# A change to a kernel

A Trainium2 kernel in Tile for eight cores. Each change is traced through the code before it is run; then its result is given, and at the end why.

## The inputs

From the reference program:

~~~python
D_MODEL = 1024
BATCH = 1
SEQ = 512
DEPTH = 2
CTX_LEN = 256
GRID_W = 64
MIX_WIDTH = D_MODEL
GLA_HEADS = 4
GLA_DV = MIX_WIDTH // 2 // GLA_HEADS
GLA_DK = GLA_DV // 2
GLA_RANK = 16
GLA_TAU = 16.0
GLA_CHUNK = 64
GLA_K_W = GLA_HEADS * GLA_DK
GLA_V_W = GLA_HEADS * GLA_DV
FOURIER_GROUPS = 4
FOURIER_WIDTH = MIX_WIDTH // 4
CONV_GROUPS = 4
CONV_WIDTH = MIX_WIDTH - GLA_V_W - FOURIER_WIDTH
CONV_K = 3
FFN_HIDDEN = -(-8 * D_MODEL // (3 * 256)) * 256
RMS_EPS = 1e-6
N_MOD = 6
STATE_COLS = GLA_K_W + GLA_V_W + 2 * GLA_RANK
IN_COLS = STATE_COLS + GLA_K_W + GLA_V_W + FOURIER_WIDTH + 3 * CONV_WIDTH
STATE_SPLITS = [GLA_K_W, GLA_K_W + GLA_V_W, GLA_K_W + GLA_V_W + GLA_RANK]
kernel_name = "hybrid_gla_fourier_conv_dit_block"
_drawn_inputs = setup_float32
def setup_float32(seed: int = 0) -> dict:
    key = jax.random.key(0)
    ks = jax.random.split(key, 24)
    f32 = jnp.float32
    D = D_MODEL
    def nrm(k, shape, scale):
        return jax.random.normal(k, shape, f32) * scale
    def gain(k, shape):
        return 1.0 + 0.05 * jax.random.normal(k, shape, f32)
    return {
        "x": nrm(ks[0], (BATCH, SEQ, D), 1.0),
        "c": nrm(ks[1], (BATCH, D), 1.0),
        "ctx": nrm(ks[2], (BATCH, CTX_LEN, D), 1.0),
        "c_ctx": nrm(ks[3], (D,), 1.0),
        "w_mod": nrm(ks[4], (DEPTH, D, N_MOD * D), 0.5 * D ** -0.5),
        "b_mod": nrm(ks[5], (DEPTH, N_MOD * D), 0.02),
        "g_mix_pre": gain(ks[6], (DEPTH, D)),
        "g_mix_post": gain(ks[7], (DEPTH, D)),
        "g_ffn_pre": gain(ks[8], (DEPTH, D)),
        "g_ffn_post": gain(ks[9], (DEPTH, D)),
        "w_in": nrm(ks[10], (DEPTH, D, IN_COLS), D ** -0.5),
        "w_dec_f": nrm(ks[11], (DEPTH, GLA_RANK, GLA_K_W), GLA_RANK ** -0.5),
        "b_dec_f": nrm(ks[12], (DEPTH, GLA_K_W), 0.1),
        "w_dec_b": nrm(ks[13], (DEPTH, GLA_RANK, GLA_K_W), GLA_RANK ** -0.5),
        "b_dec_b": nrm(ks[14], (DEPTH, GLA_K_W), 0.1),
        "gla_norm_w": gain(ks[15], (DEPTH, GLA_V_W)),
        "conv_w": nrm(ks[16], (DEPTH, CONV_K, CONV_WIDTH), CONV_K ** -0.5),
        "conv_b": nrm(ks[17], (DEPTH, CONV_WIDTH), 0.02),
        "w_out": nrm(ks[18], (DEPTH, MIX_WIDTH, D), MIX_WIDTH ** -0.5),
        "w_ffn_in": nrm(ks[19], (DEPTH, D, 2 * FFN_HIDDEN), D ** -0.5),
        "w_ffn_out": nrm(ks[20], (DEPTH, FFN_HIDDEN, D), FFN_HIDDEN ** -0.5),
    }
def setup_float32(seed=0):
    import zlib
    import numpy as np
    out = dict(_drawn_inputs(seed))
    spreads = {}
    factors = {'ctx': 2.79,
     'c_ctx': 4.06,
     'g_mix_post': 3.214,
     'g_ffn_post': 3.18,
     'b_dec_f': 4.914,
     'b_dec_b': 4.862,
     'gla_norm_w': 5.357,
     'conv_b': 8.0}
    for name, (base, spread) in spreads.items():
        noise = np.random.default_rng([zlib.crc32(name.encode()), seed]).standard_normal(out[name].shape)
        drawn = base * np.exp(spread * noise) if base else spread * noise
        out[name] = __import__('jax').numpy.asarray(drawn.astype(out[name].dtype))
    for name, factor in factors.items():
        out[name] = (out[name] * factor).astype(out[name].dtype)
    return out
def setup_inputs():
    return {k: jnp.asarray(v).astype(jnp.bfloat16) for k, v in setup_float32(0).items()}
~~~

## The kernel

This version passes the check below. Parts that the changes do not touch are left out, as marked.

~~~python
import math
import numpy as np
import ml_dtypes
import concourse.bass as bass
from concourse import mybir
from concourse.kernels.custom_comms.mesh import tile_mesh_einops_device
DT = mybir.dt
BF = DT.bfloat16
F32 = DT.float32
AF = mybir.ActivationFunctionType
OP = mybir.AluOpType
GROUPS = [list(range(8))]
ALL = ("core_a", "core_b", "hbm")
HEAD = ("core_a", "core_b")
EPS = 1e-6
KT = 8
NS = 22
# ... lines 18 to 28 left out
def _consts():
    p = np.arange(128)
    j, i = p[:, None], p[None, :]
    same = (j // 64) == (i // 64)
# ... lines 33 to 40 stand in the diff
    parts["cum_f"] = same * (jc <= ic) * s
    parts["cum_b"] = same * (jc >= ic) * s
    parts["rem_f"] = same * (jc > ic) * s
    parts["rem_b"] = same * (jc < ic) * s
    parts["msk_f"] = same * (jc <= ic) * 1.0
    parts["msk_b"] = same * (jc >= ic) * 1.0
# ... lines 47 to 51 left out
    for nm, fn in (("dftc", np.cos), ("dfts", lambda a: -np.sin(a))):
# ... lines 53 to 58 left out
        parts[nm] = m.reshape(128, 512)
# ... lines 60 to 71 left out
def _pos():
    n, dim, gw = 512, 1024, 64
# ... lines 74 to 82 left out
def kernel(tc, ins, outs):
    nc = tc.nc
    out = outs[0]
    cst_np, coff = _consts()
    cst_d = nc.inline_tensor(cst_np, name="cst_tab")
    dft_d = nc.inline_tensor(_dft512(), name="dft_tab")
    pos_d = nc.inline_tensor(_pos(), name="pos_tab")
    V, S, T, G = nc.vector, nc.scalar, nc.tensor, nc.gpsimd
    def dma(o, i):
        nc.sync.dma_start(out=o, in_=i)
    with tc.sbuf_pool(name="sb", bufs=1) as sb, tc.sbuf_pool(name="wk", bufs=1) as wk, tc.psum_pool(
        name="ps", bufs=8
    ) as psp:
# ... lines 96 to 116 stand in the diff
        rows2 = sb.tile([112, 128], BF, name="rows2")
        nc.scalar.dma_start(out=rows2[96:104, :], in_=ins["c"][0, :].rearrange("(k p) -> k p", p=128))
        nc.scalar.dma_start(out=rows2[104:112, :], in_=ins["c_ctx"][:].rearrange("(k p) -> k p", p=128))
        nc.scalar.dma_start(out=rows2[0:96, :], in_=ins["b_mod"][:, :].rearrange("l (q p) -> (l q) p", p=128))
        load_mod1(0)
        xt = sb.tile([96, 1024], BF, name="xt", tag="xt")
        nc.scalar.dma_start(out=xt[0:64, :], in_=ins["x"][0, :, :])
# ... lines 124 to 137 left out
        wA = [sb.tile([128, KT, 160], BF, name=f"wA{l}") for l in range(2)]
        wQ = [sb.tile([128, KT, 64], BF, name=f"wQ{l}") for l in range(2)]
        wC = [sb.tile([128, KT, 128], BF, name=f"wC{l}") for l in range(2)]
        wRt = sb.tile([128, KT, 512], BF, name="wR")
        wR = [wRt, wRt]
        wKQ = [sb.tile([128, 2, KT, 2, 64], BF, name=f"wKQ{l}") for l in range(2)]
        wOt = sb.tile([128, KT, 1024], BF, name="wO", tag="wO")
        wO = [wOt, wOt]
        wFt = sb.tile([128, KT, 704], BF, name="wF")
        wF = [wFt, wFt]
        w2t = sb.tile([128, NS, 1024], BF, name="w2")
# ... lines 149 to 203 stand in the diff
            for i, (b, n) in enumerate(FB):
                for h in range(2):
                    tdma(
                        wF[l][:, :, 352 * h + 128 * i : 352 * h + 128 * i + n],
                        w[l, :, bass.ds(2816 * h + b + pid * n, n)].rearrange("(k p) c -> p k c", p=128),
                    )
        def load_ffn2(l):
            w = ins["w_ffn_out"]
# ... lines 212 to 226 stand in the diff
        par2 = sb.tile([128, 112], F32, name="par2")
        V.tensor_copy(par2[:], rp2[:])
        e0 = sb.tile([128, 16], F32, name="e0")
        S.activation(e0[:], par2[:, 96:112], AF.Tanh, scale=0.5)
        V.tensor_scalar(e0[:], e0[:], 0.5, 0.5, OP.mult, OP.add)
        sc = sb.tile([128, 2, KT], BF, name="sc")
        V.tensor_mul(sc[:].rearrange("p a k -> p (a k)"), e0[:], par2[:, 96:112])
        par = sb.tile([128, 72], F32, name="par")
        def small_params():
# ... lines 236 to 241 stand in the diff
        xtp = ps([128, KT, 96], BF)
        for k in range(KT):
            T.transpose(xtp[:, k, :], xt[:, 128 * k : 128 * k + 128], ident[0:96, 0:96])
        for nm in ("c", "x"):
            st = streams[nm]
            tl = st["tl"]
            res = sb.tile([128, KT, tl], F32, name=f"res_{nm}")
            if nm == "x":
                V.tensor_add(res[:], xtp[:, :, 0:64], pos[:])
            else:
# ... lines 252 to 267 stand in the diff
            w, nq, r0 = ((wm1, 2, 0), (wm2, 4, 16))[part]
            mp = ps([128, nq, 2])
            for q in range(nq):
                for k in range(KT):
                    T.matmul(
                        mp[:, q, :],
                        w[l][:, k, 128 * q : 128 * q + 128],
                        sc[:, :, k],
                        start=(k == 0),
                        stop=(k == KT - 1),
                    )
            ml = sb.tile([128, nq * 2], F32, name=f"ml{l}{part}")
            V.tensor_copy(ml[:], mp[:].rearrange("p q c -> p (q c)"))
            mg = sb.tile([128, 8, nq * 2], F32, name=f"mg{l}{part}")
            tile_mesh_einops_device(
                tc, mg[:], ml[:], repeat="R p f -> S p R f", replica_groups=GROUPS, stream="m"
# ... lines 284 to 295 stand in the diff
            for si in range(2):
                if what == "pre":
                    A = sb.tile([128, KT], F32, name=f"cA{l}{si}{sub}")
                    gpre = par[:, 32 * sub + 8 * l : 32 * sub + 8 * l + 8]
                    V.scalar_tensor_tensor(A[:], m[:, b + 8 : b + 16, si], 1.0, gpre, OP.add, OP.mult)
                    coef[l][si, sub, "A"] = A[:]
                    coef[l][si, sub, "B"] = m[:, b : b + 8, si]
                else:
                    Gt = sb.tile([128, KT], F32, name=f"cG{l}{si}{sub}")
                    gpost = par[:, 16 + 32 * sub + 8 * l : 16 + 32 * sub + 8 * l + 8]
                    V.tensor_mul(Gt[:], m[:, b + 16 : b + 24, si], gpost)
                    coef[l][si, sub, "G"] = Gt[:]
        def bk(ap, tl):
# ... lines 309 to 367 stand in the diff
            def hk(k):
                return H[:, k, :, :]
            vt = wk.tile([128, nt, 64], BF, name=f"vt_{nm}")
# ... lines 371 to 411 stand in the diff
                for d, nmd in enumerate(("rem_f", "rem_b")):
# ... lines 413 to 465 stand in the diff
                        p_[:],
                        wKQ[l][:, wi, k, :, :].rearrange("p d c -> p (d c)"),
                        hk(k),
# ... lines 469 to 480 stand in the diff
                        T.matmul(
                            gm[64 * d : 64 * d + 64, 128 * m : 128 * m + 128],
                            lg[:, m, 64 * d : 64 * d + 64],
                            C(f"{nmm}_{dn}"),
                            start=True,
                            stop=True,
                        )
                for sc_ in scales:
# ... lines 489 to 497 stand in the diff
                for m in range(nt):
                    cs = slice(128 * m, 128 * m + 128)
                    T.matmul(
                        sp[:, m, :],
                        kn[64 * d : 64 * d + 64, cs],
                        qp[64 * d : 64 * d + 64, cs],
                        start=True,
                        stop=True,
                    )
# ... lines 507 to 516 stand in the diff
                T.matmul(op_[:, cs], vt[:, m, :], Ps[1][:, m, :], start=False, stop=False)
# ... lines 518 to 542 stand in the diff
            V.scalar_tensor_tensor(
# ... lines 544 to 561 stand in the diff
            h = st["h"]
            rp_ = ps([128, 4, tl])
            for a in range(4):
                for k in range(KT):
                    T.matmul(
                        rp_[:, a, :],
                        wR[l][:, k, a : 512 : 4],
                        h[:, k, :],
                        start=(k == 0),
                        stop=(k == KT - 1),
# ... lines 572 to 582 stand in the diff
            fp = ps([128, 2, tl])
            for j in range(2):
                n = 0
                for a, dn in enumerate(("dftc", "dfts")):
                    for b in range(2):
                        T.matmul(
# ... lines 589 to 595 left out
            yf = wk.tile([128, 2, tl], BF, name=f"yf_{nm}")
            V.tensor_copy(yf[:], fp[:])
# ... lines 598 to 620 stand in the diff
            for i, M in enumerate((128, 128, 96)):
# ... lines 622 to 634 stand in the diff
                hp = sb.tile([M, 8, tl], BF, name=f"hp{i}_{nm}")
                V.scalar_tensor_tensor(
                    hp[:].rearrange("p S t -> p (S t)"), pa[:], 0.5, e[:], OP.mult, OP.mult
# ... lines 638 to 678 stand in the diff
        load_r(1)
        y = mix_out(c, 0)
# ... lines 681 to 694 stand in the diff
        y = ffn_out(c, 0)
# ... lines 696 to 722 stand in the diff
~~~

## The check

Each version is built for the chip and then run in the instruction-level simulator with its race detector on. The run must end, and the outputs must be finite and agree with the reference within bounds. A version can fail by a data race, a semaphore race, a deadlock, NaN or inf, wrong values, a read of memory that it has not written, or a refusal by the build. The simulator fills memory that was never written with NaN and refuses most reads of bytes that still belong to an earlier tile. Tile gives a tile its slot at its first write; tiles of one tag take their slots in the order in which the code first writes them, while other ready work may be reordered; a deadlock over slots is found when the kernel is built.

## Change 1, to the kernel above

~~~diff
--- before.py
+++ after.py
@@ -33,8 +33,13 @@
     jc, ic = j % 64, i % 64
     parts = {}
     parts["ident"] = np.eye(128)
-    parts["ones"] = np.ones((128, 128))
-    parts["blk32"] = ((j // 32) == (i // 32)).astype(float)
+    parts["ones"] = np.full((128, 128), 1.0 / 1024)
+    parts["blk32"] = ((j // 32) == (i // 32)) / 128.0
+    e = np.zeros((128, 128))
+    e[0] = np.asarray(EPS, ml_dtypes.bfloat16).astype(float)
+    e[1] = EPS - e[0]
+    parts["eps"] = e
+    parts["one"] = np.ones((128, 64))
     s = -1.0 / 16.0
     parts["mid_f"] = same * ((jc <= ic) * 1.0 - (jc <= 31)) * s
     parts["mid_b"] = same * ((jc >= ic) * 1.0 - (jc >= 32)) * s
@@ -96,21 +101,45 @@
         def ps(shape, dtype=F32):
             return psp.tile(shape, dtype, name="pst", tag="ps")
         NCST = cst_np.shape[1]
+        NC0 = coff["mid_f"][0]
         cst = sb.tile([128, NCST], BF, name="cst")
-        dma(cst[:], cst_d[:, :])
+        dma(cst[:, 0:NC0], cst_d[:, 0:NC0])
         def C(nm):
             o, w = coff[nm]
             return cst[:, o : o + w]
         pid = nc.sync.partition_id()
         wm1 = [sb.tile([128, KT, 256], BF, name="wm1", tag="wm1"), None]
         wm2 = [sb.tile([128, KT, 512], BF, name="wm2", tag="wm2"), None]
+        hist, gates = [], []
+        def after(d, i, why):
+            tc.add_manual_dep(
+                d.ins,
+                i.ins.name,
+                mybir.DependencyInfo(mybir.DependencyClass.Sync, mybir.DependencyReason.DATA),
+                reason=why,
+            )
+        def gate(i):
+            gates.append(i)
+        def tdma(o, i, depth=3):
+            d = nc.sync.dma_start(out=o, in_=i)
+            if len(hist) >= depth:
+                after(d, hist[-depth], "bound the weight loads in flight")
+            while gates:
+                after(d, gates.pop(), "keep the weight loads behind the exchanges")
+            hist.append(d)
         def load_mod1(l):
-            dma(wm1[l][:], ins["w_mod"][l, :, bass.ds(pid * 256, 256)].rearrange("(k p) c -> p k c", p=128))
+            for h in range(2):
+                tdma(
+                    wm1[l][:, 4 * h : 4 * h + 4, :],
+                    ins["w_mod"][l, 512 * h : 512 * h + 512, bass.ds(pid * 256, 256)].rearrange(
+                        "(k p) c -> p k c", p=128
+                    ),
+                )
         def load_mod2(l):
-            for h in range(2):
-                dma(
-                    wm2[l][:, 4 * h : 4 * h + 4, :],
-                    ins["w_mod"][l, 512 * h : 512 * h + 512, bass.ds(2048 + pid * 512, 512)].rearrange(
+            for h in range(4):
+                tdma(
+                    wm2[l][:, 2 * h : 2 * h + 2, :],
+                    ins["w_mod"][l, 256 * h : 256 * h + 256, bass.ds(2048 + pid * 512, 512)].rearrange(
                         "(k p) c -> p k c", p=128
                     ),
                 )
@@ -149,55 +178,48 @@
         w2 = [w2t, w2t]
         wdec = [sb.tile([33, 128], BF, name=f"wdec{l}") for l in range(2)]
         dft = sb.tile([128, 2, 4, 512], BF, name="dft")
-        hist = []
-        def tdma(o, i, depth=4):
-            d = nc.sync.dma_start(out=o, in_=i)
-            if len(hist) >= depth:
-                tc.add_manual_dep(
-                    d.ins,
-                    hist[-depth].ins.name,
-                    mybir.DependencyInfo(mybir.DependencyClass.Sync, mybir.DependencyReason.DATA),
-                    reason="bound the weight loads in flight",
-                )
-            hist.append(d)
         def load_in(l):
             w = ins["w_in"]
             hd = pid // 2
             def src(o, n):
                 return w[l, :, bass.ds(o, n)].rearrange("(k p) c -> p k c", p=128)
             V.memset(wdec[l][0:32, :], 0.0)
-            dma(wC[l][:, :, 32:64], w[l, :, 768:800].rearrange("(k p) c -> p k c", p=128))
+            tdma(wC[l][:, :, 32:64], w[l, :, 768:800].rearrange("(k p) c -> p k c", p=128))
             G.dma_start(out=wdec[l][0:16, 0:64], in_=ins["w_dec_f"][l, :, :])
             G.dma_start(out=wdec[l][16:32, 64:128], in_=ins["w_dec_b"][l, :, :])
             G.dma_start(out=wdec[l][32:33, 0:64], in_=ins["b_dec_f"][l : l + 1, :])
             G.dma_start(out=wdec[l][32:33, 64:128], in_=ins["b_dec_b"][l : l + 1, :])
-            dma(wC[l][:, :, 0:32], src(1824 + pid * 32, 32))
-            dma(wC[l][:, :, 64:96], src(2080 + pid * 32, 32))
-            dma(wC[l][:, :, 96:128], src(2336 + pid * 32, 32))
-            dma(wA[l][:, :, 0:64], src(256 + pid * 64, 64))
-            dma(wA[l][:, :, 64:128], src(hd * 64, 64))
-            dma(wA[l][:, :, 128:160], src(1568 + pid * 32, 32))
-            dma(wQ[l][:, :, :], src(800 + hd * 64, 64))
+            tdma(wC[l][:, :, 0:32], src(1824 + pid * 32, 32))
+            tdma(wC[l][:, :, 64:96], src(2080 + pid * 32, 32))
+            tdma(wC[l][:, :, 96:128], src(2336 + pid * 32, 32))
+            tdma(wA[l][:, :, 0:64], src(256 + pid * 64, 64))
+            tdma(wA[l][:, :, 64:128], src(hd * 64, 64))
+            tdma(wA[l][:, :, 128:160], src(1568 + pid * 32, 32))
+            tdma(wQ[l][:, :, :], src(800 + hd * 64, 64))
+        def dup_kq(l):
             for d in range(2):
                 V.tensor_copy(wKQ[l][:, 0, :, d, :], wA[l][:, :, 64:128])
                 V.tensor_copy(wKQ[l][:, 1, :, d, :], wQ[l][:, :, :])
         def load_r(l):
-            for hh in range(2):
+            for hh in range(4):
                 tdma(
-                    wR[l][:, 4 * hh : 4 * hh + 4, :],
-                    ins["w_in"][l, 512 * hh : 512 * hh + 512, 1056:1568].rearrange("(k p) c -> p k c", p=128),
+                    wR[l][:, 2 * hh : 2 * hh + 2, :],
+                    ins["w_in"][l, 256 * hh : 256 * hh + 256, 1056:1568].rearrange("(k p) c -> p k c", p=128),
                 )
         def load_dft():
             dd = dft_d[:, :].rearrange("p (a k n) -> p a k n", a=2, k=4)
             for a in range(2):
-                tdma(dft[:, a, :, :], dd[:, a, :, :])
+                for h in range(2):
+                    tdma(dft[:, a, 2 * h : 2 * h + 2, :], dd[:, a, 2 * h : 2 * h + 2, :])
         def load_out(l):
             w = ins["w_out"]
-            tdma(wO[l][:, 6:8, :], w[l, 768:1024, :].rearrange("(q a) n -> q a n", a=2))
-            tdma(wO[l][:, 4:6, :], w[l, 512:768, :].rearrange("(j p) n -> p j n", p=128))
+            for h in range(2):
+                hs = slice(512 * h, 512 * h + 512)
+                tdma(wO[l][:, 6:8, hs], w[l, 768:1024, hs].rearrange("(q a) n -> q a n", a=2))
+                tdma(wO[l][:, 4:6, hs], w[l, 512:768, hs].rearrange("(j p) n -> p j n", p=128))
             g = w[l, 0:512, :].rearrange("(q a) n -> q a n", a=4)
-            for h in range(2):
-                tdma(wO[l][:, 2 * h : 2 * h + 2, :], g[:, 2 * h : 2 * h + 2, :])
+            for a in range(4):
+                tdma(wO[l][:, a, :], g[:, a, :])
         FB = ((0, 128), (1024, 128), (2048, 96))
         def load_ffn(l):
             w = ins["w_ffn_in"]
@@ -212,15 +234,10 @@
             for i, (b, n) in enumerate(FB):
                 na_ = n // 16
                 sv = w[l, b : b + 8 * n, :].rearrange("(q a) n -> q a n", a=na_)
-                for a in range(0, na_, 2):
-                    tdma(w2[l][:, 8 * i + a : 8 * i + a + 2, :], sv[:, a : a + 2, :])
+                for a in range(na_):
+                    tdma(w2[l][:, 8 * i + a, :], sv[:, a, :])
         load_in(0)
-        load_mod2(0)
-        load_dft()
-        load_r(0)
-        load_out(0)
-        load_ffn(0)
-        load_ffn2(0)
+        dma(cst[:, NC0:NCST], cst_d[:, NC0:NCST])
         ident = C("ident")
         rp2 = ps([128, 112], BF)
         T.transpose(rp2[:], rows2[:], ident[0:112, 0:112])
@@ -236,6 +253,7 @@
             rp = ps([128, 72], BF)
             T.transpose(rp[:], rows[:], ident[0:72, 0:72])
             V.tensor_copy(par[:], rp[:])
+            V.tensor_scalar(par[:, 0:64], par[:, 0:64], 0.375, None, OP.mult)
         streams = {}
         for nm, tl in (("c", 32), ("x", 64)):
             streams[nm] = dict(nm=nm, tl=tl, T=8 * tl, nt=tl // 16, nch=tl // 8, si=1 if nm == "c" else 0)
@@ -252,16 +270,16 @@
                 V.tensor_copy(res[:], xtp[:, :, 64:96])
             st["res"] = res
             nt = st["nt"]
-            st["vblk"] = sb.tile([128, nt, 128], BF, name=f"vblk_{nm}")
-            G.memset(st["vblk"][:], 0.0)
             st["lra"] = sb.tile([33, 8 * tl], BF, name=f"lra_{nm}")
             V.memset(st["lra"][32:33, :], 1.0)
             ns = st["nch"] + (1 if nm == "c" else 0)
             st["ns"] = ns
+            st["vblk"] = sb.tile([128, st["nt"], 128], BF, name=f"vblk_{nm}")
+            G.memset(st["vblk"][:], 0.0)
             st["d0"] = sb.tile([128, 64, ns], F32, name=f"d0_{nm}")
-            st["d1"] = sb.tile([128, 64, ns], F32, name=f"d1_{nm}")
             G.memset(st["d0"][:], 0.0)
-            G.memset(st["d1"][:], 0.0)
+        zero = sb.tile([128, 64], BF, name="zero")
+        V.memset(zero[:], 0.0)
         coef = [{}, {}]
         modt = [sb.tile([128, 48, 2], F32, name=f"modt{l}") for l in range(2)]
         def mod_part(l, part):
@@ -284,12 +302,13 @@
             )
             nr = 8 * nq
             bm = par2[:, 48 * l + r0 : 48 * l + r0 + nr]
-            V.tensor_tensor(
+            st_ = V.tensor_tensor(
                 modt[l][:, r0 : r0 + nr, :],
                 mg[:].rearrange("p R (q c) -> p (R q) c", c=2),
                 bm.unsqueeze(2).to_broadcast([128, nr, 2]),
                 OP.add,
             )
+            return st_
         def coefs(l, sub, what):
             m = modt[l]
             b = 24 * sub
@@ -309,59 +328,76 @@
             return ap.unsqueeze(2).to_broadcast([128, KT, tl])
         def bt(ap, tl):
             return ap.unsqueeze(1).to_broadcast([128, KT, tl])
-        def rsqrt(out, ssum, n, tl, nm):
-            m = wk.tile([128, tl], F32, name=f"rm_{nm}")
-            V.tensor_scalar(m[:], ssum, 1.0 / n, EPS, OP.mult, OP.add)
+        def rsqrt(out, m, tl, nm):
             y = wk.tile([128, tl], DT.int32, name=f"ry_{nm}")
-            V.tensor_scalar(y[:], m[:].bitcast(DT.int32), -0.5, 1597463007.0, OP.mult, OP.add)
+            V.tensor_scalar(y[:], m.bitcast(DT.int32), -0.5, 1597463007.0, OP.mult, OP.add)
             yf = y[:].bitcast(F32)
             t = wk.tile([128, tl], F32, name=f"rt_{nm}")
-            V.tensor_tensor(t[:], m[:], yf, OP.mult)
+            V.tensor_tensor(t[:], m, yf, OP.mult)
             V.tensor_tensor(t[:], t[:], yf, OP.mult)
-            V.scalar_tensor_tensor(m[:], t[:], -10.0 / 3.0, t[:], OP.add, OP.mult)
-            V.tensor_scalar(m[:], m[:], 0.375, 1.875, OP.mult, OP.add)
-            V.tensor_tensor(out, m[:], yf, OP.mult)
-        def rstd_of(src, st):
+            V.scalar_tensor_tensor(t[:], t[:], -10.0 / 3.0, t[:], OP.add, OP.mult)
+            V.scalar_tensor_tensor(out, t[:], 5.0, yf, OP.add, OP.mult)
+        def halves(st):
+            return (slice(0, 4), slice(4, 8)) if st["nm"] == "x" else (slice(0, 8),)
+        def mean_sq(srcs, st):
             tl = st["tl"]
+            sp = ps([128, tl])
+            T.matmul(sp[:], C("eps")[0:2, :], C("one")[0:2, 0:tl], start=True, stop=False)
             sq = wk.tile([128, KT, tl], BF, name=f"sq_{st['nm']}")
-            S.activation(sq[:], src, AF.Square)
-            sp = ps([128, tl])
-            for k in range(KT):
-                T.matmul(sp[:], C("ones"), sq[:, k, :], start=(k == 0), stop=(k == KT - 1))
-            r = wk.tile([128, tl], F32, name=f"rstd_{st['nm']}")
-            rsqrt(r[:], sp[:], 1024, tl, st["nm"])
+            k0 = 0
+            for src, n in srcs:
+                S.activation(sq[:, k0 : k0 + n, :], src, AF.Square)
+                for k in range(k0, k0 + n):
+                    T.matmul(sp[:], C("ones"), sq[:, k, :], start=False, stop=(k == KT - 1))
+                k0 += n
+            return sp
+        def rstd(sp, st):
+            r = wk.tile([128, st["tl"]], F32, name=f"rstd_{st['nm']}")
+            rsqrt(r[:], sp[:], st["tl"], st["nm"])
             return r
+        def bkn(ap, tl, ks):
+            a = ap[:, ks]
+            return a.unsqueeze(2).to_broadcast([128, a.shape[1], tl])
+        def btn(ap, tl, ks):
+            return ap.unsqueeze(1).to_broadcast([128, ks.stop - ks.start, tl])
         def pre_stats(st):
-            st["r"] = rstd_of(st["res"][:], st)
-        def pre_apply(st, l, sub):
+            return mean_sq([(st["res"][:, ks, :], ks.stop - ks.start) for ks in halves(st)], st)
+        def pre_apply(st, sp, l, sub, early=True):
             tl, nm = st["tl"], st["nm"]
             A, B = coef[l][st["si"], sub, "A"], coef[l][st["si"], sub, "B"]
             xs = wk.tile([128, KT, tl], F32, name=f"xs_{nm}", tag=f"big_{nm}", bufs=2)
-            V.tensor_tensor(xs[:], st["res"][:], bk(A, tl), OP.mult)
-            V.tensor_tensor(xs[:], xs[:], bt(st["r"][:], tl), OP.mult)
+            if not early:
+                r = rstd(sp, st)
+            for ks in halves(st):
+                V.tensor_tensor(xs[:, ks, :], st["res"][:, ks, :], bkn(A, tl, ks), OP.mult)
+            if early:
+                r = rstd(sp, st)
             h = sb.tile([128, KT, tl], BF, name=f"h_{nm}")
             H = sb.tile([128, KT, 8, tl], BF, name=f"H_{nm}")
-            for q in range(2):
-                ks = slice(4 * q, 4 * q + 4)
-                V.tensor_tensor(
-                    h[:, ks, :], xs[:, ks, :], B[:, ks].unsqueeze(2).to_broadcast([128, 4, tl]), OP.add
-                )
+            for q, ks in enumerate(halves(st)):
+                V.tensor_tensor(xs[:, ks, :], xs[:, ks, :], btn(r[:], tl, ks), OP.mult)
+                V.tensor_tensor(h[:, ks, :], xs[:, ks, :], bkn(B, tl, ks), OP.add)
                 tile_mesh_einops_device(
-                    tc, H[:, ks, :, :], h[:, ks, :], repeat="R p k t -> S p k R t", replica_groups=GROUPS, stream=nm
+                    tc, H[:, ks, :, :], h[:, ks, :], repeat="R p k t -> S p k R t", replica_groups=GROUPS,
+                    stream=f"{nm}{q}",
                 )
             st["h"], st["H"] = h, H
         def pre_norm(st, l, sub):
-            pre_stats(st)
-            pre_apply(st, l, sub)
-        def post_norm(st, l, sub, y):
+            pre_apply(st, pre_stats(st), l, sub)
+        def post_norm(st, l, sub, ysrc, last=None):
             tl = st["tl"]
             Gt = coef[l][st["si"], sub, "G"]
             ys = wk.tile([128, KT, tl], F32, name=f"ys_{st['nm']}", tag=f"big_{st['nm']}", bufs=2)
-            V.tensor_tensor(ys[:], y[:], bk(Gt, tl), OP.mult)
-            r = rstd_of(y[:], st)
-            V.tensor_tensor(ys[:], ys[:], bt(r[:], tl), OP.mult)
-            V.tensor_tensor(st["res"][:], st["res"][:], ys[:], OP.add)
-        def mixer(st, l, state_only):
+            n = KT // len(ysrc)
+            for i, y in enumerate(ysrc):
+                ks = slice(n * i, n * i + n)
+                V.tensor_tensor(ys[:, ks, :], y[:], bkn(Gt, tl, ks), OP.mult)
+            r = rstd(mean_sq([(y[:], n) for y in ysrc], st), st)
+            for ks in halves(st):
+                V.tensor_tensor(ys[:, ks, :], ys[:, ks, :], btn(r[:], tl, ks), OP.mult)
+                dst = st["res"] if last is None else last
+                V.tensor_tensor(dst[:, ks, :], st["res"][:, ks, :], ys[:, ks, :], OP.add)
+        def mixer(st, l, state_only, started=None):
             nm, tl, Tn, nt, nch, ns = st["nm"], st["tl"], st["T"], st["nt"], st["nch"], st["ns"]
             H = st["H"]
             rpt = 128 // tl
@@ -371,41 +407,41 @@
             ut = wk.tile([128, nt, 32], BF, name=f"ut_{nm}")
             kt_ = wk.tile([128, nt, 64], BF, name=f"ktok_{nm}")
             wid = 128 if state_only else 160
-            if not state_only:
-                t3 = ps([128, Tn])
+            c0, c1 = (32, 64) if state_only else (0, 128)
+            t3 = ps([c1 - c0, Tn])
+            for k in range(KT):
+                i = T.matmul(t3[:], wC[l][:, k, c0:c1], hk(k), start=(k == 0), stop=(k == KT - 1))
+                if k == 0 and started:
+                    started(i)
+            V.tensor_copy(st["lra"][0:32, :], t3[32 - c0 : 64 - c0, :])
+            tps = []
+            def tok(m):
+                if m % 2 == 0:
+                    tps.append(ps([128, 2, wid]))
                 for k in range(KT):
-                    T.matmul(t3[:], wC[l][:, k, :], hk(k), start=(k == 0), stop=(k == KT - 1))
-                t3s = wk.tile([128, Tn], BF, name=f"t3s_{nm}")
-                S.activation(t3s[:], t3[:], AF.Copy)
-                V.tensor_copy(st["lra"][0:32, :], t3[32:64, :])
-            else:
-                t3 = ps([32, Tn])
-                for k in range(KT):
-                    T.matmul(t3[:], wC[l][:, k, 32:64], hk(k), start=(k == 0), stop=(k == KT - 1))
-                V.tensor_copy(st["lra"][0:32, :], t3[:])
+                    T.matmul(
+                        tps[-1][:, m % 2, :],
+                        H[:, k, rpt * m : rpt * m + rpt, :].rearrange("p R t -> p (R t)"),
+                        wA[l][:, k, 0:wid],
+                        start=(k == 0),
+                        stop=(k == KT - 1),
+                    )
+            tok(0)
             gp = ps([128, nt, 128])
             for m in range(nt):
                 T.matmul(gp[:, m, :], st["lra"][:, 128 * m : 128 * m + 128], wdec[l][:], start=True, stop=True)
             lg = wk.tile([128, nt, 128], BF, name=f"lg_{nm}")
             S.activation(lg[:], gp[:], AF.Softplus, scale=-1.0)
-            for m0 in range(0, nt, 2):
-                tp = ps([128, 2, wid])
-                for mm in range(2):
-                    m = m0 + mm
-                    for k in range(KT):
-                        T.matmul(
-                            tp[:, mm, :],
-                            H[:, k, rpt * m : rpt * m + rpt, :].rearrange("p R t -> p (R t)"),
-                            wA[l][:, k, 0:wid],
-                            start=(k == 0),
-                            stop=(k == KT - 1),
-                        )
-                sl = slice(m0, m0 + 2)
-                S.activation(vt[:, sl, :], tp[:, :, 0:64], AF.Copy)
+            S.preload_act_table_set("exp_and_others")
+            for m in range(1, nt):
+                tok(m)
+            for j, tp in enumerate(tps):
+                sl = slice(2 * j, 2 * j + 2)
                 S.activation(kt_[:, sl, :], tp[:, :, 64:128], AF.Copy)
                 V.tensor_copy(st["vblk"][0:64, sl, 0:64], tp[0:64, :, 0:64])
                 V.tensor_copy(st["vblk"][64:128, sl, 64:128], tp[64:128, :, 0:64])
                 if not state_only:
+                    S.activation(vt[:, sl, :], tp[:, :, 0:64], AF.Copy)
                     V.tensor_copy(ut[:, sl, :], tp[:, :, 128:160])
             ul = ps([128, nt, 128])
             for m in range(nt):
@@ -413,53 +449,18 @@
                     T.matmul(
                         ul[:, m, 64 * d : 64 * d + 64], C(nmd), lg[:, m, 64 * d : 64 * d + 64], start=True, stop=True
                     )
-            e4 = wk.tile([128, nt, 2, 64], BF, name=f"e4_{nm}")
-            S.activation(e4[:].rearrange("p m d c -> p m (d c)"), ul[:], AF.Exp)
-            V.tensor_tensor(e4[:], e4[:], kt_[:].unsqueeze(2).to_broadcast([128, nt, 2, 64]), OP.mult)
             gl = ps([128, nch])
             for m in range(nt):
                 T.matmul(gl[0:64, 2 * m : 2 * m + 2], lg[:, m, 0:64], C("ind_f"), start=True, stop=True)
                 o = nch - 2 - 2 * m
                 T.matmul(gl[64:128, o : o + 2], lg[:, m, 64:128], C("ind_b"), start=True, stop=True)
-            dec = wk.tile([128, nch], F32, name=f"dec_{nm}")
-            S.activation(dec[:], gl[:], AF.Exp)
-            G.tensor_copy(
-                st["d0"][:, :, 1:ns], dec[:, 0 : ns - 1].unsqueeze(1).to_broadcast([128, 64, ns - 1])
-            )
-            ds = ps([128, nch, 64])
-            for n in range(nch):
-                m, par_ = n // 2, n % 2
-                for d in range(2):
-                    sl = n if d == 0 else nch - 1 - n
-                    T.matmul(
-                        ds[64 * d : 64 * d + 64, sl, :],
-                        e4[:, m, d, :],
-                        st["vblk"][:, m, 64 * par_ : 64 * par_ + 64],
-                        start=True,
-                        stop=True,
-                    )
-            V.tensor_copy(st["d1"][:, :, 1:ns], ds[:, 0 : ns - 1, :].rearrange("p s v -> p v s"))
-            if nm == "x":
-                V.tensor_copy(st["d1"][:, :, 0], streams["c"]["sfin"])
-            Sd = wk.tile([128, 64, ns], BF, name=f"S_{nm}")
-            V.tensor_tensor_scan(
-                Sd[:].rearrange("p v s -> p (v s)"),
-                st["d0"][:].rearrange("p v s -> p (v s)"),
-                st["d1"][:].rearrange("p v s -> p (v s)"),
-                0.0,
-                OP.mult,
-                OP.add,
-            )
-            if nm == "c":
-                st["sfin"] = Sd[:, :, ns - 1]
-            if state_only:
-                return
-            Sc = wk.tile([128, nch, 64], BF, name=f"Sc_{nm}")
-            S.activation(Sc[0:64], Sd[0:64, :, 0:nch].rearrange("p v s -> p s v"), AF.Copy)
-            for n in range(nch):
-                V.tensor_copy(Sc[64:128, n, :], Sd[64:128, :, nch - 1 - n])
-            kq = []
-            for wi, scl in ((0, 1.0), (1, 0.125)):
+            e4 = wk.tile([128, nt, 2, 64], BF, name=f"e4_{nm}")
+            S.activation(e4[:].rearrange("p m d c -> p m (d c)"), ul[:], AF.Exp)
+            S.activation(
+                st["d0"][:, :, 1:ns], gl[:, 0 : ns - 1].unsqueeze(1).to_broadcast([128, 64, ns - 1]), AF.Exp
+            )
+            V.tensor_tensor(e4[:], e4[:], kt_[:].unsqueeze(2).to_broadcast([128, nt, 2, 64]), OP.mult)
+            def proj(wi, scl):
                 p_ = ps([128, Tn])
                 for k in range(KT):
                     T.matmul(
@@ -469,12 +470,11 @@
                         start=(k == 0),
                         stop=(k == KT - 1),
                     )
-                s_ = wk.tile([128, Tn], BF, name=f"kq{len(kq)}_{nm}")
+                s_ = wk.tile([128, Tn], BF, name=f"kq{wi}_{nm}")
                 S.activation(s_[:], p_[:], AF.Copy, scale=scl)
-                kq.append(s_)
-            ks, qs = kq
+                return s_
             es = []
-            for nmm, scales in (("mid", (1.0, -1.0)), ("cum", (1.0,))):
+            def gexp(nmm, scales):
                 gm = ps([128, Tn])
                 for m in range(nt):
                     for d, dn in enumerate("fb"):
@@ -489,9 +489,63 @@
                     e = wk.tile([128, Tn], BF, name=f"ex{len(es)}_{nm}")
                     S.activation(e[:], gm[:], AF.Exp, scale=sc_)
                     es.append(e)
-            for e, b in zip(es, (qs, ks, qs)):
-                V.tensor_tensor(e[:], e[:], b[:], OP.mult)
+            if not state_only:
+                P1 = sb.tile([128, 8, tl], BF, name=f"P1_{nm}")
+                P2 = sb.tile([32, 8, tl], BF, name=f"P2_{nm}")
+                P1f = P1[:].rearrange("p S t -> p (S t)")
+                t3s = wk.tile([128, Tn], BF, name=f"t3s_{nm}")
+                S.activation(t3s[:], t3[:], AF.Copy)
+                ks = proj(0, 1.0)
+                gexp("mid", (1.0, -1.0))
+                z = wk.tile([32, Tn], BF, name=f"z_{nm}")
+                ac = wk.tile([32, Tn], BF, name=f"ac_{nm}")
+                cw = 64 + 4 * l
+                V.tensor_tensor(z[:], t3s[64:96, :], t3s[96:128, :], OP.mult)
+                V.tensor_scalar(ac[:], z[:], par[0:32, cw + 1 : cw + 2], par[0:32, cw + 3 : cw + 4], OP.mult, OP.add)
+            ds = ps([128, 64, ns])
+            init = streams["c"]["sfin"] if nm == "x" else zero[:]
+            T.matmul(ds[:, :, 0], C("ident"), init, start=True, stop=True)
+            for n in range(nch):
+                m, p0 = n // 2, 64 * (n % 2)
+                for d in range(2):
+                    sl = (n if d == 0 else nch - 1 - n) + 1
+                    if sl < ns:
+                        T.matmul(
+                            ds[64 * d : 64 * d + 64, :, sl],
+                            e4[:, m, d, :],
+                            st["vblk"][:, m, p0 : p0 + 64],
+                            start=True,
+                            stop=True,
+                        )
+            Sd = wk.tile([128, 64, ns], BF, name=f"S_{nm}")
+            V.tensor_tensor_scan(
+                Sd[:].rearrange("p v s -> p (v s)"),
+                st["d0"][:].rearrange("p v s -> p (v s)"),
+                ds[:].rearrange("p v s -> p (v s)"),
+                0.0,
+                OP.mult,
+                OP.add,
+            )
+            if nm == "c":
+                st["sfin"] = Sd[:, :, ns - 1]
+            if state_only:
+                return
+            qs = proj(1, 0.125)
+            gexp("cum", (1.0,))
             qp, kn, qg = es
+            V.tensor_tensor(kn[:], kn[:], ks[:], OP.mult)
+            V.tensor_tensor(qp[:], qp[:], qs[:], OP.mult)
+            fo = ps([128, Tn])
+            nf = 1 if nm == "x" else 2
+            for a in range(2):
+                for m in range(nt):
+                    T.matmul(
+                        fo[64 + 32 * a : 96 + 32 * a, :],
+                        ut[:, m, :],
+                        dft[:, a, m, 0 : 512 : nf],
+                        start=(m == 0),
+                        stop=(m == nt - 1),
+                    )
             Ps = []
             for d, dn in enumerate("fb"):
                 sp = ps([128, nt, 128])
@@ -507,10 +561,19 @@
                 P_ = wk.tile([128, nt, 128], BF, name=f"P{d}_{nm}")
                 V.tensor_tensor(P_[:], sp[:], C(f"msk_{dn}").unsqueeze(1).to_broadcast([128, nt, 128]), OP.mult)
                 Ps.append(P_)
-            P1 = sb.tile([128, 8, tl], BF, name=f"P1_{nm}")
-            P2 = sb.tile([32, 8, tl], BF, name=f"P2_{nm}")
-            P1f = P1[:].rearrange("p S t -> p (S t)")
-            op_ = ps([64, Tn])
+            V.tensor_tensor(qg[:], qg[:], qs[:], OP.mult)
+            S.activation(P1f[64:128, :], fo[64:128, :], AF.Copy, scale=1.0 / math.sqrt(Tn * 64))
+            def a2a(dst, src, a, nmp):
+                tile_mesh_einops_device(
+                    tc, dst, src, rearrange="R (p a) S t -> S (R p) a t", sizes={"a": a},
+                    replica_groups=GROUPS, stream=f"{nm}{nmp}",
+                )
+            Yc = sb.tile([128, 2, tl], BF, name=f"Yc_{nm}")
+            Yf = sb.tile([128, 4, tl], BF, name=f"Yf_{nm}")
+            Yo = sb.tile([128, 4, tl], BF, name=f"Yo_{nm}")
+            a2a(Yf[:, 0:2, :], P1[64:96, :, :], 2, "p0")
+            a2a(Yf[:, 2:4, :], P1[96:128, :, :], 2, "p1")
+            op_, ob_ = ps([64, Tn]), ps([64, Tn])
             for m in range(nt):
                 cs = slice(128 * m, 128 * m + 128)
                 T.matmul(op_[:, cs], vt[:, m, :], Ps[0][:, m, :], start=True, stop=False)
@@ -518,25 +581,10 @@
                 for q in range(2):
                     n = 2 * m + q
                     c2 = slice(64 * n, 64 * n + 64)
-                    T.matmul(op_[:, c2], Sc[:, n, :], qg[:, c2], start=False, stop=(q == 1))
-            V.tensor_copy(P1f[0:64, :], op_[:])
-            fo = ps([128, Tn])
-            nf = 1 if nm == "x" else 2
-            for a in range(2):
-                for m in range(nt):
-                    T.matmul(
-                        fo[64 + 32 * a : 96 + 32 * a, :],
-                        ut[:, m, :],
-                        dft[:, a, m, 0 : 512 : nf],
-                        start=(m == 0),
-                        stop=(m == nt - 1),
-                    )
-            S.activation(P1f[64:128, :], fo[64:128, :], AF.Copy, scale=1.0 / math.sqrt(Tn * 64))
-            z = wk.tile([32, Tn], BF, name=f"z_{nm}")
-            ac = wk.tile([32, Tn], BF, name=f"ac_{nm}")
-            cw = 64 + 4 * l
-            V.tensor_tensor(z[:], t3s[64:96, :], t3s[96:128, :], OP.mult)
-            V.tensor_scalar(ac[:], z[:], par[0:32, cw + 1 : cw + 2], par[0:32, cw + 3 : cw + 4], OP.mult, OP.add)
+                    T.matmul(op_[:, c2], Sd[0:64, :, n], qg[0:64, c2], start=False, stop=(q == 1))
+                    T.matmul(ob_[:, c2], Sd[64:128, :, nch - 1 - n], qg[64:128, c2], start=True, stop=True)
+            V.tensor_tensor(P1f[0:64, :], op_[:], ob_[:], OP.add)
+            a2a(Yo[:], P1[0:64, :, :], 4, "p2")
             V.scalar_tensor_tensor(
                 ac[:, 1:Tn], z[:, 0 : Tn - 1], par[0:32, cw : cw + 1], ac[:, 1:Tn], OP.mult, OP.add
             )
@@ -544,18 +592,7 @@
                 ac[:, 0 : Tn - 1], z[:, 1:Tn], par[0:32, cw + 2 : cw + 3], ac[:, 0 : Tn - 1], OP.mult, OP.add
             )
             V.tensor_tensor(P2[:].rearrange("p S t -> p (S t)"), ac[:], t3s[0:32, :], OP.mult)
-            def a2a(dst, src, a):
-                tile_mesh_einops_device(
-                    tc, dst, src, rearrange="R (p a) S t -> S (R p) a t", sizes={"a": a},
-                    replica_groups=GROUPS, stream=nm,
-                )
-            Yc = sb.tile([128, 2, tl], BF, name=f"Yc_{nm}")
-            Yf = sb.tile([128, 4, tl], BF, name=f"Yf_{nm}")
-            Yo = sb.tile([128, 4, tl], BF, name=f"Yo_{nm}")
-            a2a(Yc[:], P2[:], 2)
-            a2a(Yf[:, 0:2, :], P1[64:96, :, :], 2)
-            a2a(Yf[:, 2:4, :], P1[96:128, :, :], 2)
-            a2a(Yo[:], P1[0:64, :, :], 4)
+            a2a(Yc[:], P2[:], 2, "p3")
             st["Yc"], st["Yf"], st["Yo"] = Yc, Yf, Yo
         def gate_r(st, l):
             nm, tl = st["nm"], st["tl"]
@@ -572,11 +609,29 @@
                     )
             e = wk.tile([128, 4, tl], F32, name=f"re_{nm}")
             S.activation(e[:], rp_[:], AF.Tanh, scale=0.5)
+            S.preload_act_table_set("softplus_and_others")
             V.scalar_tensor_tensor(e[:], e[:], 1.0, rp_[:], OP.add, OP.mult)
             sr = wk.tile([128, 4, tl], BF, name=f"sr_{nm}")
             gw = gnw[:, l, :].unsqueeze(2).to_broadcast([128, 4, tl])
-            V.scalar_tensor_tensor(sr[:], e[:], 0.5, gw, OP.mult, OP.mult)
+            V.scalar_tensor_tensor(sr[:], e[:], 0.1875, gw, OP.mult, OP.mult)
             st["sr"] = sr
+        def acc(st, nslot, w, rhs, parts):
+            tl = st["tl"]
+            ys = [ps([128, ks.stop - ks.start, tl]) for ks in halves(st)]
+            seen = 0
+            for part in parts:
+                for ks, y in zip(halves(st), ys):
+                    for o in range(ks.start, ks.stop):
+                        for n, k in enumerate(part):
+                            T.matmul(
+                                y[:, o - ks.start, :],
+                                w[:, k, 128 * o : 128 * o + 128],
+                                rhs(k),
+                                start=(seen + n == 0),
+                                stop=(seen + n == nslot - 1),
+                            )
+                seen += len(part)
+            return ys
         def mix_out(st, l):
             nm, tl = st["nm"], st["tl"]
             Yo, Yf, Yc = st["Yo"], st["Yf"], st["Yc"]
@@ -598,23 +653,18 @@
             sq = wk.tile([128, 4, tl], BF, name=f"osq_{nm}")
             S.activation(sq[:], Yo[:], AF.Square)
             sp = ps([128, tl])
+            T.matmul(sp[:], C("eps")[0:2, :], C("one")[0:2, 0:tl], start=True, stop=False)
             for a in range(4):
-                T.matmul(sp[:], C("blk32"), sq[:, a, :], start=(a == 0), stop=(a == 3))
-            r = wk.tile([128, tl], F32, name=f"orstd_{nm}")
-            rsqrt(r[:], sp[:], 128, tl, nm)
+                T.matmul(sp[:], C("blk32"), sq[:, a, :], start=False, stop=(a == 3))
             yg = wk.tile([128, 4, tl], BF, name=f"yg_{nm}")
             V.tensor_tensor(yg[:], Yo[:], st["sr"][:], OP.mult)
+            r = wk.tile([128, tl], F32, name=f"orstd_{nm}")
+            rsqrt(r[:], sp[:], tl, nm)
             V.tensor_tensor(yg[:], yg[:], r[:].unsqueeze(1).to_broadcast([128, 4, tl]), OP.mult)
-            rhs = [yg[:, a, :] for a in range(4)] + [yf[:, 0, :], yf[:, 1, :], Yc[:, 0, :], Yc[:, 1, :]]
-            order = [6, 7, 4, 5, 0, 1, 2, 3]
-            y = ps([128, KT, tl])
-            for o in range(KT):
-                for n, k in enumerate(order):
-                    T.matmul(
-                        y[:, o, :], wO[l][:, k, 128 * o : 128 * o + 128], rhs[k], start=(n == 0), stop=(n == 7)
-                    )
-            return y
-        def ffn_in(st, l):
+            def rhs(k):
+                return yg[:, k, :] if k < 4 else yf[:, k - 4, :] if k < 6 else Yc[:, k - 6, :]
+            return acc(st, 8, wO[l], rhs, [[4, 5, 6, 7], [0, 1, 2, 3]])
+        def ffn_in(st, l, started=None):
             nm, tl, Tn = st["nm"], st["tl"], st["T"]
             H = st["H"]
             Hs = sb.tile([128, NS, tl], BF, name=f"Hs_{nm}")
@@ -622,13 +672,15 @@
                 pa, pu = ps([M, Tn]), ps([M, Tn])
                 for p_, base in ((pa, 0), (pu, 352)):
                     for k in range(KT):
-                        T.matmul(
+                        mmi = T.matmul(
                             p_[:],
                             wF[l][:, k, base + 128 * i : base + 128 * i + M],
                             H[:, k, :, :],
                             start=(k == 0),
                             stop=(k == KT - 1),
                         )
+                if i == 0 and started:
+                    started(mmi)
                 e = wk.tile([M, Tn], F32, name=f"fe_{nm}", tag=f"big_{nm}", bufs=2)
                 S.activation(e[:], pa[:], AF.Tanh, scale=0.5)
                 V.scalar_tensor_tensor(e[:], e[:], 1.0, pu[:], OP.add, OP.mult)
@@ -638,41 +690,43 @@
                 )
                 tile_mesh_einops_device(
                     tc, Hs[:, 8 * i : 8 * i + M // 16, :], hp[:], rearrange="R (p a) S t -> S (R p) a t",
-                    sizes={"p": 16}, replica_groups=GROUPS, stream=nm,
+                    sizes={"p": 16}, replica_groups=GROUPS, stream=f"{nm}h{i}",
                 )
             st["Hs"] = Hs
         def ffn_out(st, l):
-            tl = st["tl"]
-            y = ps([128, KT, tl])
-            for o in range(KT):
-                for s in range(NS):
-                    T.matmul(
-                        y[:, o, :],
-                        w2[l][:, s, 128 * o : 128 * o + 128],
-                        st["Hs"][:, s, :],
-                        start=(s == 0),
-                        stop=(s == NS - 1),
-                    )
-            return y
+            hs = st["Hs"]
+            return acc(
+                st, NS, w2[l], lambda k: hs[:, k, :], [list(range(8)), list(range(8, 16)), list(range(16, 22))]
+            )
         c, x = streams["c"], streams["x"]
-        mod_part(0, 0)
+        got = mod_part(0, 0)
+        gate(got)
+        load_r(0)
+        load_mod2(0)
+        load_dft()
         small_params()
-        pre_stats(c)
-        pre_stats(x)
+        spc, spx = pre_stats(c), pre_stats(x)
         coefs(0, 0, "pre")
-        pre_apply(c, 0, 0)
-        pre_apply(x, 0, 0)
+        pre_apply(c, spc, 0, 0)
+        pre_apply(x, spx, 0, 0)
+        dup_kq(0)
+        gate_r(c, 0)
+        gate_r(x, 0)
+        def loads_c(i):
+            gate(i)
+            load_out(0)
+        def loads_x(i):
+            gate(i)
+            load_ffn(0)
+            load_ffn2(0)
+        mixer(c, 0, False, loads_c)
         mod_part(0, 1)
+        mixer(x, 0, False, loads_x)
         coefs(0, 0, "post")
         coefs(0, 1, "pre")
         coefs(0, 1, "post")
-        for l in (1,):
-            wm1[l] = sb.tile([128, KT, 256], BF, name="wm1", tag="wm1")
-            wm2[l] = sb.tile([128, KT, 512], BF, name="wm2", tag="wm2")
-        mixer(c, 0, False)
-        gate_r(c, 0)
-        mixer(x, 0, False)
-        gate_r(x, 0)
+        wm1[1] = sb.tile([128, KT, 256], BF, name="wm1", tag="wm1")
+        wm2[1] = sb.tile([128, KT, 512], BF, name="wm2", tag="wm2")
         load_mod1(1)
         load_mod2(1)
         load_in(1)
@@ -681,14 +735,14 @@
         post_norm(c, 0, 0, y)
         pre_norm(c, 0, 1)
         y = mix_out(x, 0)
-        load_out(1)
         post_norm(x, 0, 0, y)
         pre_norm(x, 0, 1)
+        load_out(1)
         ffn_in(c, 0)
         ffn_in(x, 0)
-        load_ffn(1)
         mod_part(1, 0)
         mod_part(1, 1)
+        dup_kq(1)
         for sub in range(2):
             coefs(1, sub, "pre")
             coefs(1, sub, "post")
@@ -696,27 +750,31 @@
         post_norm(c, 0, 1, y)
         pre_norm(c, 1, 0)
         y = ffn_out(x, 0)
-        load_ffn2(1)
         post_norm(x, 0, 1, y)
         pre_norm(x, 1, 0)
+        gate_r(x, 1)
         mixer(c, 1, True)
-        mixer(x, 1, False)
-        gate_r(x, 1)
+        def loads_1(i):
+            gate(i)
+            load_ffn(1)
+            load_ffn2(1)
+        mixer(x, 1, False, loads_1)
         y = mix_out(x, 1)
         post_norm(x, 1, 0, y)
         pre_norm(x, 1, 1)
         ffn_in(x, 1)
         y = ffn_out(x, 1)
-        post_norm(x, 1, 1, y)
         xb = sb.tile([128, KT, 64], BF, name="xb")
-        V.tensor_copy(xb[:], x["res"][:])
-        tp = ps([64, 1024], BF)
-        for k in range(KT):
-            T.transpose(tp[:, 128 * k : 128 * k + 128], xb[:, k, :], ident)
+        post_norm(x, 1, 1, y, xb)
         xo = sb.tile([64, 1024], BF, name="xo", tag="xt")
-        S.activation(xo[:], tp[:], AF.Copy)
-        og = sb.tile([64, 8, 1024], BF, name="og", tag="wO")
-        tile_mesh_einops_device(
-            tc, og[:], xo[:], repeat="R t f -> S t R f", replica_groups=GROUPS, stream="x"
-        )
-        dma(out[0, :, :].rearrange("(R t) f -> t R f", t=64), og[:])
+        og = sb.tile([64, 2, 8, 512], BF, name="og", tag="wO")
+        for q in range(2):
+            cs = slice(512 * q, 512 * q + 512)
+            tp = ps([64, 512], BF)
+            for k in range(4):
+                T.transpose(tp[:, 128 * k : 128 * k + 128], xb[:, 4 * q + k, :], ident)
+            S.activation(xo[:, cs], tp[:], AF.Copy)
+            tile_mesh_einops_device(
+                tc, og[:, q], xo[:, cs], repeat="R t f -> S t R f", replica_groups=GROUPS, stream=f"x{q}"
+            )
+            dma(out[0, :, cs].rearrange("(R t) f -> t R f", t=64), og[:, q])
~~~

### Trace

1. Hunks, in the diff's order.
 - Constants: "ones" becomes 1/1024, "blk32" becomes 1/128, and "eps" and "one" are added.
 - Loads: `cst` is loaded in two parts. `tdma` gets depth 3 and gates. Weight loads are cut finer, and `dup_kq` is split off.
 - `small_params`: `par[:, 0:64]` is scaled by 0.375.
 - Streams: `d1` goes and `zero` comes. `mod_part` returns its last add.
 - Norms: `rsqrt`, `mean_sq`, `pre_apply` and `post_norm` are rewritten, with x in two halves.
 - Mixer: reordered. `ds` carries the initial state in PSUM, `Sc` is gone, and `ob_` is a new bank.
 - `gate_r`: the factor is 0.1875.
 - `acc`: new, used by `mix_out` and `ffn_out`.
 - Main order, stream names and the output tail change.

2. Do the constants keep the mean square? 1/1024 and 1/128 are powers of two, exact in bf16. `e[0]` is EPS rounded to bf16 and `e[1]` the remainder, so `C("eps")[0:2, :]` against ones gives EPS. The eps matmul has `start=True`, and the later ones have `start=False` on the same columns `[128, tl]`. That is one group in one bank, so it accumulates properly.

3. Is the missing factor in `rsqrt` paid back? The old form was 0.375·(t−10/3)t + 1.875; the new is (t−10/3)t + 5, larger by 1/0.375. `par` columns 32·sub+8·l and 16+32·sub+8·l fill 0..63, all scaled, and they feed A as `(m+1)*gpre` and G as `m*gpost`. The GLA norm takes 0.5·0.375 = 0.1875. The factor balances. The new PSUM operand `m` is the only PSUM tensor in each of those instructions.

4. Is anything read from `cst` before its load? The first DMA covers ident, ones, blk32, eps and one, which precede `mid_f` in the dictionary. The second covers the rest and is issued after `load_in(0)`, before any `C("mid_f")`, `C("rem_f")` or `C("ind_f")` read is traced. Closed by `dma(cst[:, NC0:NCST], cst_d[:, NC0:NCST])`.

5. Can the gates lock up? `load_r(0)` waits for `got`, which needs `wm1[0]`, loaded earlier. `load_out(0)` waits for the first matmul of `mixer(c, 0)`, which needs `wC[0]` from `load_in(0)` and `H_c`, neither later on the queue. `load_mod2(1)` reuses tag wm2, and `mod_part(0, 1)` is written before it. `load_ffn(1)` overwrites `wF` after both `ffn_in(., 0)` calls. No cycle shows in the printed lines; the exchange helper's own code is not printed.

6. PSUM slots in the x mixer: t3, tps0, gp, tps1, ul, gl, p_, gm make eight, and `ds` is ninth. `ds` needs a freed slot; t3's, for one, is freed by the `lra` copy and the `t3s` activation, both written before `ds`. It is [128,64,8] fp32, 2048 bytes, exactly one bank; for c it is 64·5·4 = 1280. Slots then turn over in order.

7. Is `ds` fully written? Column 0 comes from `C("ident")` times `init`. For x, d=0 gives sl = 1..7 for n = 0..6, and n = 7 gives 8, skipped; d=1 gives sl = 8 for n = 0, skipped, then 7..1. Each matmul is a complete group, so a later `start=True` clearing bits loses no data. At s = 0 `d0` is 0, so the scan restarts at the initial state. Good.

8. `op_` and `ob_`: within one m, `op_[:, cs]` opens with `start=True`, and the next three matmuls finish it before m+1 opens. `ob_` holds single-shot groups in another bank. Then `V.tensor_tensor(P1f[0:64, :], op_[:], ob_[:], OP.add)` has both inputs in PSUM. The Trainium skill's PSUM page says VectorE may take at most one tensor input from PSUM and that trn2 reads a second as zeros without an error. On the chip the backward inter-chunk term in `ob_` would vanish. Whether the builder refuses this or the simulator simply adds is not shown, so this is a fault of uncertain form: wrong values, a refusal, or unseen.

9. `acc` is next. Does a group finish before another opens in its bank? The loops are `for part in parts`, then halves, then `for o`, then `for n, k`. For x, `ys` is two tiles [128,4,64], 1024 bytes and one bank each. In `mix_out`, parts are [4,5,6,7] and [0,1,2,3].
 - Part 0, first half: o=0 runs k=4 with `start=True`, then 5, 6, 7 without. o=1 runs k=4 with `start=True` into the same bank and all four quadrants. o=2 and o=3 do likewise.
 - At this point group o=0 is still open: `stop` needs seen+n = 7, and only 4 of 8 slots are done.

10. What does that second `start=True` do? The PSUM page states that it clears the written-bits of the whole 2 KiB bank over the quadrants written, not the data, and that an open group's next matmul without it overwrites its partial sum. So o=1 clears o=0's bits, o=2 clears those of 0 and 1, and o=3 those of 0, 1 and 2.
 - Part 1, seen = 4: o=0, k=0 has `start=False`, finds its bits clear and overwrites. The sums over slots 4 to 7 are lost. k=1..3 then add. o=1 and o=2 go the same way; o=3 keeps its bits and its full sum.
 - For c, one bank holds o=0..7, and seven of the eight blocks lose them.

11. Size of the loss: in `mix_out` it is the Fourier and convolution contributions, half of the contraction. In `ffn_out`, with parts of 8, 8 and 6 slots, blocks 0..2 of each half lose slots 0 to 7. Part 1 sets their bits again with no `start=True`, so part 2 adds normally. All values stay finite. `post_norm` divides by the root of the mean square, which cannot restore the missing terms, and g_mix_post and g_ffn_post near 3 put the error directly into the residual. The old loops finished each o before the next, so they were not exposed.

12. Remaining: `og` is 2·8·512·2 = 16 KiB, the size of `wO`. `xb` is written by `post_norm(..., xb)` before the transposes. `t3[32 - c0 : 64 - c0, :]` gives rows 0..31 when state-only. These hold.

13. Weighing: on the chip the loss in `acc` does not depend on timing, since Tile gives matmuls into one bank of one tile queue order and nothing clears the order of parts. On the chip, by the PSUM page's rule, it yields finite, wrong outputs in both layers. The two-PSUM-input add could bring an earlier refusal if the builder checks it, but no printed line shows such a check. The forecast is wrong values.

Verdict before the run: it gives wrong values (chance of passing: 9 in 100).

### Result

The version was refused by the build.

~~~text
AssertionError: tensor_tensor: in0 and in1 cannot both be in PSUM; an instruction reads at most one non-scalar input from PSUM (copy one to SBUF first)
~~~

## Trying a fix

Step 8 found it: the message's in0 and in1 are `op_[:]` and `ob_[:]` of the `tensor_tensor` into `P1f[0:64, :]`. One must pass through SBUF; separate banks stay. Steps 9 and 10 found a second fault in `acc`, mended here by one opening matmul per bank.

~~~diff
--- before.py
+++ after.py
@@ -279,5 +279,5 @@
             st["d0"] = sb.tile([128, 64, ns], F32, name=f"d0_{nm}")
             G.memset(st["d0"][:], 0.0)
-        zero = sb.tile([128, 64], BF, name="zero")
+        zero = sb.tile([128, 256], BF, name="zero")
         V.memset(zero[:], 0.0)
         coef = [{}, {}]
@@ -504,5 +504,5 @@
                 V.tensor_scalar(ac[:], z[:], par[0:32, cw + 1 : cw + 2], par[0:32, cw + 3 : cw + 4], OP.mult, OP.add)
             ds = ps([128, 64, ns])
-            init = streams["c"]["sfin"] if nm == "x" else zero[:]
+            init = streams["c"]["sfin"] if nm == "x" else zero[:, 0:64]
             T.matmul(ds[:, :, 0], C("ident"), init, start=True, stop=True)
             for n in range(nch):
@@ -584,5 +584,7 @@
                     T.matmul(op_[:, c2], Sd[0:64, :, n], qg[0:64, c2], start=False, stop=(q == 1))
                     T.matmul(ob_[:, c2], Sd[64:128, :, nch - 1 - n], qg[64:128, c2], start=True, stop=True)
-            V.tensor_tensor(P1f[0:64, :], op_[:], ob_[:], OP.add)
+            obs = wk.tile([64, Tn], F32, name=f"obs_{nm}", tag=f"big_{nm}", bufs=2)
+            V.tensor_copy(obs[:], ob_[:])
+            V.tensor_tensor(P1f[0:64, :], op_[:], obs[:], OP.add)
             a2a(Yo[:], P1[0:64, :, :], 4, "p2")
             V.scalar_tensor_tensor(
@@ -619,4 +621,6 @@
             tl = st["tl"]
             ys = [ps([128, ks.stop - ks.start, tl]) for ks in halves(st)]
+            for y in ys:
+                T.matmul(y[:].rearrange("p o t -> p (o t)"), C("ident"), zero[:], start=True, stop=False)
             seen = 0
             for part in parts:
@@ -628,5 +632,5 @@
                                 w[:, k, 128 * o : 128 * o + 128],
                                 rhs(k),
-                                start=(seen + n == 0),
+                                start=False,
                                 stop=(seen + n == nslot - 1),
                             )
~~~

The add now reads one PSUM and one SBUF operand, and `obs` fits the existing `big` slots exactly. In `acc` a zero matmul over 256 columns sets every bit once, so parts only add. `zero` grows by 384 bytes per partition. What remains is a fault later in the build that the refusal hid, in slots or in the many new stream names, whose helper is not printed; a pass is more likely than not. Chance of passing: 66 in 100.

The patched version stopped with an error in the simulator.

~~~text
concourse.bass_interp.WorkerFailure: Worker process crashed during simulation: 2 (exit code 1), 3 (exit code 1), 5 (exit code 1), 7 (exit code 1)
Worker 2 raised RuntimeError: I-1024: start=False matmul into pst_986 outside an open accumulation group in that PSUM bank (none started, already stopped, or the data belongs to another group): missing start=True?
(The other workers' errors are in this exception's `raised`, and on stderr.)
~~~

### A second try, on top of the first

The build refusal is gone, but the first patch fell short in `acc`: it opened one group per bank and still stopped it once per block. The message names a `start=False` matmul after a stop. If tiles and instructions share one count, the numbers fit c's `mix_out`: tile 986, zero matmul 987, part 0's 32 matmuls 988 to 1019, block `o=0` of part 1 at 1020 to 1023. The last has `seen + n == nslot - 1`, so it stops the group; I-1024 is `o=1, k=0`. The flag was kept from the change, whose blocks each meant to be a group. This repair stops each bank's group once, after every block. A closing zero matmul over the whole tile overlaps all blocks, so its place does not rest on their order.

~~~diff
--- before.py
+++ after.py
@@ -633,7 +633,9 @@
                                 rhs(k),
                                 start=False,
-                                stop=(seen + n == nslot - 1),
+                                stop=False,
                             )
                 seen += len(part)
+            for y in ys:
+                T.matmul(y[:].rearrange("p o t -> p (o t)"), C("ident"), zero[:], start=False, stop=True)
             return ys
         def mix_out(st, l):
~~~

Each bank now has one opening and one closing matmul over 256 columns, with every block matmul between them inside the open group, for c and both halves of x. Adding zero leaves the sums as they are, and no new memory is taken. The mixers before the first `acc` appear to have run, but the layer 1 mixer, later exchanges and the output tail may still hide a race or a second fault. A pass is the likelier end. Chance of passing: 75 in 100.

The patched version passed the check.

The run confirms that the build takes the add with one PSUM operand and that one opening and one stop per bank satisfy the simulator; the patched version was not run on a chip. The patch cures both faults and keeps the parts of `acc`. The loss of sums is removed by the first try's opening matmul. By the PSUM page `last_mm` has no observable effect on trn2, so the second try's move of the stop answers only the simulator's rule. The patch adds two matmuls per bank and one copy in each full mixer. The flags alone, set on the first and last block of each tile, look like another place to mend. No hunk ran alone.

## Why change 1 failed

The rule that decides the case is on the Trainium skill's PSUM page: a VectorE instruction may take at most one tensor input from PSUM. The earlier kernel kept it, because both directions summed in `op_` through `Sc`, and one `V.tensor_copy(P1f[0:64, :], op_[:])` read them.

The second fault is in `acc`. A `first_mm` matmul clears the bits of its whole bank over the quadrants that it writes, so groups open together there may share only one such start. The simulator also ties `start=False` to a group that is still open in the bank, so that group may be stopped only after its last matmul. The first try kept the first half of this and broke the second. The old loops over `o` finished each block before the next, which protected them from both.

On a chip. The build refuses this version, so no program exists and nothing reaches a chip.

The trace in hindsight. Step 8 found the line and the rule, but left the form open: "Whether the builder refuses this or the simulator simply adds is not shown". Step 13 then ranked the `acc` loss first because "no printed line shows such a check". The check's list names a refusal by the build as a way to fail, and such a refusal comes before any value is computed. The printed operands and the PSUM page were enough to make this add a certain breach of the rule; that the build tests for it is shown only by the message.

Steps 9 to 11 rest on the PSUM page's rule for `first_mm`. No version ran with the change's own `start` flags in `acc`, so the loss of sums is not run. The first try replaced those starts with one per bank, and its run stopped on the flag it had kept, `stop=(seen + n == nslot - 1)`. The patched version opens and closes each bank once.

Step 6's "ninth" is right for x; which slot `ds` takes first is immaterial here.

To carry over. When a change merges two PSUM tiles in one VectorE instruction, count its PSUM tensor inputs; more than one is refused by the build, which comes before any wrong value found elsewhere. When it leaves several blocks open at once in one bank and the same quadrants, set `start` only on the first matmul issued there and, for the simulator, `stop` only on the last.
